# A change to a kernel

A Trainium2 kernel in Tile. Each change is traced through the code before it is run; then its result is given, and at the end why.

## The inputs

From the reference program:

~~~python
D_MODEL = 2048
BATCH = 1
SEQ = 512
DEPTH = 1
N_MIXERS = 4
Q_BLOCK = 128
EPS = 1e-6
FOX_HEADS = 16
FOX_HEAD_DIM = D_MODEL // FOX_HEADS
LRU_WIDTH = 2688
LRU_BLOCKS = 16
LRU_BLOCK_DIM = LRU_WIDTH // LRU_BLOCKS
CONV_WIDTH = 4
LRU_C = 8.0
SB_HEADS = 16
SB_HEAD_DIM = D_MODEL // SB_HEADS
MLSTM_HEADS = 4
MLSTM_QK_DIM = D_MODEL // 2 // MLSTM_HEADS
MLSTM_V_DIM = D_MODEL // MLSTM_HEADS
MLSTM_CHUNK = 64
MLSTM_M_INIT = -1e30
D_FF = 4 * D_MODEL
kernel_name = 'interleaved_fox_rglru_stickbreak_mlstm_trunk'
_drawn_inputs = setup_inputs
def setup_inputs(seed: int = 0) -> dict:
    key = jax.random.key(seed)
    ks = jax.random.split(key, 24)
    n0, n1, n2, n3 = _n_of(0), _n_of(1), _n_of(2), _n_of(3)
    D, W, NB, bd = D_MODEL, LRU_WIDTH, LRU_BLOCKS, LRU_BLOCK_DIM
    x = jax.random.normal(ks[0], (BATCH, SEQ, D), jnp.float32)
    norm_g = 1.0 + 0.02 * jax.random.normal(ks[1], (DEPTH, 4, D), jnp.float32)
    mlp_w1 = _dense(ks[2], (DEPTH, D, D_FF), D)
    mlp_w2 = _dense(ks[3], (DEPTH, D_FF, D), D_FF)
    fox_w_in = _dense(ks[4], (n0, D, 3 * D + FOX_HEADS), D)
    fox_b_f = 3.0 + 0.1 * jax.random.normal(ks[5], (n0, FOX_HEADS), jnp.float32)
    fox_w_out = _dense(ks[6], (n0, D, D), D)
    lru_w_in = _dense(ks[7], (n1, D, 2 * W), D)
    lru_conv_w = _dense(ks[8], (n1, CONV_WIDTH, W), CONV_WIDTH)
    lru_conv_b = 0.01 * jax.random.normal(ks[9], (n1, W), jnp.float32)
    lru_w_r = _dense(ks[10], (n1, NB, bd, bd), bd)
    lru_b_r = 0.01 * jax.random.normal(ks[11], (n1, W), jnp.float32)
    lru_w_i = _dense(ks[12], (n1, NB, bd, bd), bd)
    lru_b_i = 0.01 * jax.random.normal(ks[13], (n1, W), jnp.float32)
    a_c = jax.random.uniform(ks[14], (n1, W), jnp.float32, minval=0.9, maxval=0.999)
    p = a_c ** (1.0 / LRU_C)
    lru_lambda = jnp.log(p) - jnp.log1p(-p)
    lru_w_out = _dense(ks[15], (n1, W, D), W)
    sb_w_in = _dense(ks[16], (n2, D, 3 * D), D)
    sb_w_out = _dense(ks[17], (n2, D, D), D)
    mlstm_w_in = _dense(ks[18], (n3, D, 3 * D + 2 * MLSTM_HEADS), D)
    mlstm_b_if = jnp.stack([-1.0 + 0.1 * jax.random.normal(ks[19], (n3, MLSTM_HEADS), jnp.float32),
                            3.0 + 0.1 * jax.random.normal(ks[20], (n3, MLSTM_HEADS), jnp.float32)], axis=1)
    mlstm_head_g = 1.0 + 0.02 * jax.random.normal(ks[21], (n3, D), jnp.float32)
    mlstm_w_out = _dense(ks[22], (n3, D, D), D)
    return {'x': x, 'norm_g': norm_g, 'mlp_w1': mlp_w1, 'mlp_w2': mlp_w2,
            'fox_w_in': fox_w_in, 'fox_b_f': fox_b_f, 'fox_w_out': fox_w_out,
            'lru_w_in': lru_w_in, 'lru_conv_w': lru_conv_w, 'lru_conv_b': lru_conv_b,
            'lru_w_r': lru_w_r, 'lru_b_r': lru_b_r, 'lru_w_i': lru_w_i, 'lru_b_i': lru_b_i,
            'lru_lambda': lru_lambda, 'lru_w_out': lru_w_out,
            'sb_w_in': sb_w_in, 'sb_w_out': sb_w_out,
            'mlstm_w_in': mlstm_w_in, 'mlstm_b_if': mlstm_b_if, 'mlstm_head_g': mlstm_head_g,
            'mlstm_w_out': mlstm_w_out}
def setup_inputs(seed=0):
    import zlib
    import numpy as np
    out = dict(_drawn_inputs(seed))
    spreads = {}
    factors = {}
    for name, (base, spread) in spreads.items():
        noise = np.random.default_rng([zlib.crc32(name.encode()), seed]).standard_normal(out[name].shape)
        drawn = base * np.exp(spread * noise) if base else spread * noise
        out[name] = __import__('jax').numpy.asarray(drawn.astype(out[name].dtype))
    for name, factor in factors.items():
        out[name] = (out[name] * factor).astype(out[name].dtype)
    return out
~~~

## The kernel

This version passes the check below. Parts that the changes do not touch are left out, as marked.

~~~python
import math
from contextlib import ExitStack
import concourse.bass as bass
import concourse.tile as tile
from concourse import mybir
from concourse.masks import make_identity
from concourse._compat import with_exitstack
F32 = mybir.dt.float32
F32R = mybir.dt.float32r
AF = mybir.ActivationFunctionType
ALU = mybir.AluOpType
AX = mybir.AxisListType
P = 128
S = 512
D = 2048
H = 16
DFF = 8192
KT = D // P
FT = DFF // P
# ... lines 20 to 46 stand in the diff
            if between:
                between(i)
            nc.sync.dma_start(raw[:, c], src[:, c])
            nc.scalar.copy(hi[:, c], raw[:, c])
            nc.vector.tensor_tensor(out=lo[:, c], in0=raw[:, c], in1=f32(hi[:, c]), op=ALU.subtract)
        return hi, lo
    def mm3(o, a, b, start, stop):
        nc.tensor.matmul(o, a[0], b[0], start=start, stop=False)
        nc.tensor.matmul(o, a[0], b[1], start=False, stop=False)
# ... lines 56 to 63 stand in the diff
        nc.vector.tensor_scalar(out=s, in0=s, scalar1=0.25 / D, scalar2=0.25 * EPS, op0=ALU.mult, op1=ALU.add)
        return s
    def rsqrt_mean(r, last, part, pool, n, name):
        v = pool.tile([P, n], F32, tag=f"rs_v{n}", name=f"v_{name}", bufs=2)
        y = pool.tile([P, n], F32, tag=f"rs_y{n}", name=f"y_{name}", bufs=2)
        nc.vector.scalar_tensor_tensor(out=v, in0=last, scalar=0.25 / D, in1=part, op0=ALU.mult, op1=ALU.add)
        if n == 1:
            nc.scalar.activation(y, last, AF.Sqrt, bias=part, scale=0.25 / D)
        else:
            nc.scalar.activation(y, v, AF.Sqrt)
        nc.vector.reciprocal(r, y)
        nc.vector.tensor_tensor(out=v, in0=v, in1=r, op=ALU.mult)
        nc.vector.tensor_tensor(out=v, in0=v, in1=y, op=ALU.add)
        nc.vector.reciprocal(r, v)
    def to_row(col, pool, name):
        ps = psum_att(f"row_{name}")
        for t in range(TT):
            dg = pool.tile([P, P], F32, tag="dg", name=f"dg_{name}_{t}", bufs=2)
            nc.vector.tensor_scalar(out=dg, in0=ident, scalar1=col[:, t:t + 1], scalar2=None, op0=ALU.mult)
            nc.tensor.matmul(ps[:, t * P:(t + 1) * P], ones, dg, start=True, stop=True)
        return ps
    ones = cpool.tile([P, P], F32, name="ones")
    nc.vector.memset(ones, 1.0)
    gc = cpool.tile([P, 2, KT], F32, name="gc")
    nc.scalar.dma_start(gc, gcol)
    bft = cpool.tile([H, 1], F32, name="bft")
# ... lines 90 to 97 stand in the diff
        nc.scalar.activation(t, ones[:, 0:1], AF.Sqrt)
    load_sqrt()
    warm = psum_att("warm")
    for i in range(WARM):
        nc.tensor.matmul(warm[:, 0:P], ones, ones, start=True, stop=True)
# ... lines 103 to 109 stand in the diff
        rq = vp.tile([P, S], F32, name="rq")
        cum = vp.tile([H, S], F32, name="cum")
        xg = []
        def v_units(g, before=None):
            pv = [psum_acc(f"pv_{g}_{t}") for t in range(TT)]
            def unit(kb):
                def go():
                    if before:
                        w = load_split(wv[g, kb], f"v{g}_{kb}", 2, lambda i: before(2 * kb + i))
                    else:
                        w = load_split(wv[g, kb], f"v{g}_{kb}")
                    for kk in range(2):
                        k = 2 * kb + kk
                        b = [z[:, kk * 512:(kk + 1) * 512] for z in w]
                        for t in range(TT):
                            a = [z[:, t * P:(t + 1) * P] for z in xg[k]]
                            mm3(pv[t], a, b, k == 0, k == KT - 1)
                return go
# ... lines 128 to 135 stand in the diff
                    vs.append((vh, vl))
                v32 = vp.tile([P, 512], F32, tag="v32", name=f"v32_{g}")
                nc.scalar.activation(v32, pv[TT - 1], AF.Copy, scale=r0col[:, TT - 1:TT])
                return vs, v32
            return [unit(kb) for kb in range(8)], evac
        with ExitStack() as st:
            sp = st.enter_context(tc.tile_pool(name="sp", bufs=2))
# ... lines 143 to 145 left out
            def prep_x(k):
                xr = sp.tile([P, S], F32, tag="xr", name=f"xr_{k}", bufs=4)
                nc.sync.dma_start(xr, xT[:, k, :])
                ah, al = act_pair()
# ... lines 150 to 160 left out
                else:
                    sq = sp.tile([P, S], F32, tag="sq", name=f"sq_{k}")
# ... lines 163 to 193 left out
            nc.vector.tensor_scalar(out=u, in0=e, scalar1=1.0, scalar2=None, op0=ALU.add)
            lnu = small("lnu")
            nc.scalar.activation(lnu, u, AF.Ln)
            nc.vector.scalar_tensor_tensor(out=e, in0=u, scalar=-1.0, in1=e, op0=ALU.add, op1=ALU.subtract)
            nc.vector.tensor_tensor(out=lnu, in0=lnu, in1=e, op=ALU.subtract)
            nc.vector.scalar_tensor_tensor(out=z, in0=z, scalar=0.0, in1=lnu, op0=ALU.min, op1=ALU.subtract)
# ... lines 200 to 206 stand in the diff
                def go():
                    src = wq if which == "q" else wk
                    if hb == 0:
                        res["p" + which] = psum_acc(f"p{which}_{h}")
                    ps = res["p" + which]
                    w = load_split(src[h, :, hb * 1024:(hb + 1) * 1024], f"{which}{h}_{hb}")
                    for kk in range(8):
                        k = hb * 8 + kk
                        a = [zz[:, kk * P:(kk + 1) * P] for zz in w]
# ... lines 216 to 223 stand in the diff
                        res[which] = (th, tl)
                        res[which + "32"] = t
                return go
            return [unit("q", 0), unit("q", 1), unit("k", 0), unit("k", 1)], res
        def attention(h, res, vs, v32):
            hl = h % 4
            lg, pts = [], []
            def scores():
# ... lines 232 to 235 left out
                for i in range(TT):
                    n = (i + 1) * P
                    ps = psum_att(f"s_{h}_{i}")
# ... lines 239 to 253 left out
            def turn():
                for j in range(TT):
                    n = S - j * P
                    ps = psum_att(f"t_{h}_{j}")
                    for i in range(j, TT):
                        nc.tensor.transpose(ps[:, (i - j) * P:(i - j + 1) * P], lg[i][:, j * P:(j + 1) * P], ident)
                    if j == TT - 1:
                        t = ap_.tile([P, P], F32, tag="pt3", name=f"pt3_{h}")
# ... lines 262 to 269 stand in the diff
            def values():
                ps = psum_att(f"o_{h}")
                c = slice(hl * P, (hl + 1) * P)
# ... lines 273 to 281 stand in the diff
            units, res = proj(h)
            if h % 4 == 0 and h > 0:
                vu, evac_v = v_units(h // 4)
                for n, u in enumerate(vu):
# ... lines 286 to 294 left out
            for n, u in enumerate(units):
# ... lines 296 to 300 left out
                elif pending and n == 3:
                    pending[2]()
                elif h == 0 and n == 2:
                    pcc = psum_att("pcc")
                    for t in range(TT):
                        nc.tensor.transpose(pcc[:, t * H:(t + 1) * H], cum[:, t * P:(t + 1) * P], ident[:H, :H])
                    nc.vector.tensor_copy(ccol, pcc[:, 0:TT * H].rearrange("p (t h) -> p t h", t=TT))
# ... lines 308 to 316 stand in the diff
            w = load_split(wo[c, kb], f"o{c}_{kb}")
            for kk in range(2):
                h = 2 * kb + kk
                if o_hl[h] is None:
                    split_o(h)
                b = [zz[:, kk * 512:(kk + 1) * 512] for zz in w]
                for t in ts:
                    mm3(py[t], [zz[:, t * P:(t + 1) * P] for zz in o_hl[h]], b, h == 0, h == H - 1)
        for kb in range(8):
            out_unit(py0, 0, kb)
            if kb == 0:
                pending[0]()
            elif kb == 2:
                pending[1]()
# ... lines 331 to 550 stand in the diff
    from concourse.bass_utils import run_bass_kernel_spmd
    a = {n: np.asarray(v) for n, v in inputs.items()}
    x = a["x"][0]
    w_in = a["fox_w_in"][0]
    def by_column(w):
        n = w.shape[1] // P
# ... lines 557 to 563 stand in the diff
        "wq": by_column(w_in[:, :D]),
        "wk": by_column(w_in[:, D:2 * D]),
# ... lines 566 to 573 stand in the diff
    }
    arrays = {n: np.ascontiguousarray(v) for n, v in arrays.items()}
    nc = bacc.Bacc("TRN2", target_bir_lowering=False, num_devices=1)
    aps = {n: nc.dram_tensor(f"in_{n}", v.shape, mybir.dt.from_np(v.dtype), kind="ExternalInput").ap() for n, v in arrays.items()}
    out = nc.dram_tensor("out_y", (S, D), F32, kind="ExternalOutput").ap()
    with tile.TileContext(nc) as tc:
        fox_layer(tc, *aps.values(), out)
    r = run_bass_kernel_spmd(nc, [{f"in_{n}": v for n, v in arrays.items()}], core_ids=[0])
    return r.results[0]["out_y"].reshape(1, S, D)
~~~

## The check

Each version is built for the chip and then run in the instruction-level simulator with its race detector on. The run must end, and the outputs must be finite and agree with the reference within bounds. A version can fail by a data race, a semaphore race, a deadlock, NaN or inf, wrong values, a read of memory that it has not written, or a refusal by the build. The simulator fills memory that was never written with NaN and refuses most reads of bytes that still belong to an earlier tile. Tile gives a tile its slot at its first write; tiles of one tag take their slots in the order in which the code first writes them, while other ready work may be reordered; a deadlock over slots is found when the kernel is built. The race detector takes semaphore waits and drains, with what follows from them, as order. Queue order serves between TensorE's matmuls and transposes, except in the row-tile case below; on another engine it does not order a compute instruction's write after an earlier compute instruction's read, whatever the distance. It also counts as data races, when nothing orders them, two engines on one PSUM bank and 32-partition quadrant, reads included; two matmuls from different row tiles of one tiling mode into one bank and quadrant; and two Pool instructions in which different Q7 cores both read or both write the same 16 partitions, the cores being counted from each operand's start partition. A wait on an engine's compute instruction covers its earlier compute instructions. Most reads of SBUF or PSUM bytes last written under another tensor's name are refused, padding included.

## Change 1, to the kernel above

~~~diff
--- before.py
+++ after.py
@@ -20,27 +20,44 @@
 TT = S // P
 NC = D // 512
 NPLACE = KT + 2
+SLOT = 7 * 256
+NRING = 8
+WBASE = NRING * 2 * SLOT
+NCOL = WBASE + 4 * SLOT
+ABASE = NPLACE * 1024
+NPAIR = FT // 2
+NSTR = NPAIR - 2
+CHUNK = 6
 WARM = 9
 EPS = 1e-6
 NEG = -3.0e38
 @with_exitstack
-def fox_layer(ctx, tc, xT, x, wq, wk, wv, wf, wo, w1, w2, gcol, grow, bf, out):
+def fox_layer(ctx, tc, xT, x, wq, wk, wv, wf, wo, w1p, w1s, w2s, w2p, gcol, grow, bf, out):
     nc = tc.nc
-    wpool = ctx.enter_context(tc.tile_pool(name="wpool", bufs=4))
     cpool = ctx.enter_context(tc.tile_pool(name="cpool", bufs=1))
+    wpool = ctx.enter_context(tc.tile_pool(name="wpool", bufs=3))
     ps_acc = ctx.enter_context(tc.tile_pool(name="ps_acc", bufs=4, space=bass.MemoryType.PSUM))
     ps_att = ctx.enter_context(tc.tile_pool(name="ps_att", bufs=4, space=bass.MemoryType.PSUM))
     dpool = ctx.enter_context(tc.tile_pool(name="dpool", bufs=1, space=bass.MemoryType.DRAM))
+    opr = cpool.tile([P, NCOL], F32R, name="opr")
     def psum_acc(name):
         return ps_acc.tile([P, 512], F32, tag="acc", name=name)
     def psum_att(name):
         return ps_att.tile([P, 512], F32, tag="att", name=name)
+    bank = [0]
+    def psum(name):
+        bank[0] += 1
+        return psum_acc(name) if bank[0] % 8 in (1, 2, 3, 4) else psum_att(name)
     def f32(ap):
         return ap.bitcast(F32)
+    def raw_tile(name):
+        return wpool.tile([P, 2048], F32, tag="raw", name=name)
+    wplace = [-1]
     def load_split(src, name, pieces=1, between=None):
-        raw = wpool.tile([P, 1024], F32, tag="raw", name=f"raw_{name}", bufs=3)
-        hi = wpool.tile([P, 1024], F32R, tag="whi", name=f"whi_{name}")
-        lo = wpool.tile([P, 1024], F32R, tag="wlo", name=f"wlo_{name}")
+        wplace[0] += 1
+        at = WBASE + wplace[0] % 3 * 2048
+        raw = raw_tile(f"raw_{name}")
+        hi, lo = opr[:, at:at + 1024], opr[:, at + 1024:at + 2048]
         n = 1024 // pieces
         for i in range(pieces):
             c = slice(i * n, (i + 1) * n)
@@ -56,8 +73,10 @@
         nc.tensor.matmul(o, a[1], b[0], start=False, stop=stop)
     def act_pair():
         place[0] += 1
-        i = place[0] % NPLACE
-        return acth[:, i, :], actl[:, i, :]
+        i = place[0] % NPLACE * 1024
+        return opr[:, i:i + 512], opr[:, i + 512:i + 1024]
+    def att_op(at, n):
+        return opr[:, ABASE + at:ABASE + at + n], opr[:, ABASE + at + n:ABASE + at + 2 * n]
     def part_mean(ssq, n, pool, name):
         s = pool.tile([P, n], F32, tag=f"pm_{n}", name=f"s_{name}", bufs=2)
         nc.vector.tensor_reduce(s, ssq, axis=AX.X, op=ALU.add)
@@ -90,8 +109,6 @@
     nc.gpsimd.dma_start(bft, bf)
     ident = cpool.tile([P, P], F32, name="ident")
     make_identity(nc, ident)
-    acth = cpool.tile([P, NPLACE, 512], F32R, name="acth")
-    actl = cpool.tile([P, NPLACE, 512], F32R, name="actl")
     place = [-1]
     def load_sqrt():
         t = cpool.tile([P, 1], F32, tag="sqt", name="sqt")
@@ -103,7 +120,7 @@
     r0col = cpool.tile([P, TT], F32, name="r0col")
     ccol = cpool.tile([P, TT, H], F32, name="ccol")
     cumd = dpool.tile([H, S], F32, name="cumd")
-    vpool = ctx.enter_context(tc.tile_pool(name="vpool", bufs=1))
+    od = dpool.tile([H, P, S], F32, name="od")
     with ExitStack() as att:
         vp = att.enter_context(tc.tile_pool(name="vp", bufs=1))
         rrow = vp.tile([P, S], F32, name="rrow")
@@ -128,8 +145,7 @@
             def evac():
                 vs = []
                 for t in range(TT):
-                    vh = vp.tile([P, 512], F32R, tag=f"vh{t}", name=f"vh_{g}_{t}")
-                    vl = vp.tile([P, 512], F32R, tag=f"vl{t}", name=f"vl_{g}_{t}")
+                    vh, vl = att_op(1024 * t, 512)
                     r = r0col[:, t:t + 1]
                     nc.scalar.activation(vh, pv[t], AF.Copy, scale=r)
                     nc.vector.scalar_tensor_tensor(out=vl, in0=pv[t], scalar=r, in1=f32(vh), op0=ALU.mult, op1=ALU.subtract)
@@ -200,7 +216,6 @@
             nc.vector.tensor_tensor_scan(out=cum, data0=ones[:H, 0:1].to_broadcast([H, S]), data1=z, initial=0.0, op0=ALU.mult, op1=ALU.add)
             nc.gpsimd.dma_start(cumd, cum)
         ap_ = att.enter_context(tc.tile_pool(name="ap_", bufs=1))
-        att32 = [None] * H
         def proj(h):
             res = {}
             def unit(which, hb):
@@ -216,8 +231,7 @@
                         mm3(ps, a, xg[k], k == 0, k == KT - 1)
                     if hb == 1:
                         t = ap_.tile([P, S], F32, tag=which + "32", name=f"{which}32_{h}")
-                        th = ap_.tile([P, S], F32R, tag=which + "h", name=f"{which}h_{h}")
-                        tl = ap_.tile([P, S], F32R, tag=which + "l", name=f"{which}l_{h}")
+                        th, tl = att_op(4096 if which == "q" else 5120, S)
                         nc.vector.tensor_tensor(out=t, in0=ps, in1=rq if which == "q" else rrow, op=ALU.mult)
                         nc.scalar.copy(th, t)
                         nc.vector.tensor_tensor(out=tl, in0=t, in1=f32(th), op=ALU.subtract)
@@ -262,8 +276,7 @@
                         nc.scalar.copy(t, ps[:, :n])
                         pts.append(t)
                     else:
-                        th = ap_.tile([P, n], F32R, tag=f"pth{j}", name=f"pth_{h}_{j}")
-                        tl = ap_.tile([P, n], F32R, tag=f"ptl{j}", name=f"ptl_{h}_{j}")
+                        th, tl = att_op(6144 + (0, 1024, 1792)[j], n)
                         nc.scalar.copy(th, ps[:, :n])
                         nc.vector.tensor_tensor(out=tl, in0=ps[:, :n], in1=f32(th), op=ALU.subtract)
                         pts.append((th, tl))
@@ -273,9 +286,9 @@
                 for j in range(TT - 1):
                     mm3(ps[:, j * P:], [vv[:, c] for vv in vs[j]], pts[j], j == 0, False)
                 nc.tensor.matmul(ps[:, (TT - 1) * P:], v32[:, c], pts[TT - 1], start=False, stop=True)
-                o = vpool.tile([P, S], F32, tag="yg", name=f"o32_{h}", bufs=H)
+                o = ap_.tile([P, S], F32, tag="o32", name=f"o32_{h}", bufs=4)
                 nc.scalar.copy(o, ps)
-                att32[h] = o
+                nc.sync.dma_start(od[h], o)
             return scores, turn, values
         pending = None
         for h in range(H):
@@ -308,9 +321,11 @@
             pending = attention(h, res, *vcur)
         o_hl = [None] * H
         def split_o(h):
+            o = ap_.tile([P, S], F32, tag="o32", name=f"o_{h}", bufs=4)
+            nc.sync.dma_start(o, od[h])
             ah, al = act_pair()
-            nc.scalar.copy(ah, att32[h])
-            nc.vector.tensor_tensor(out=al, in0=att32[h], in1=f32(ah), op=ALU.subtract)
+            nc.scalar.copy(ah, o)
+            nc.vector.tensor_tensor(out=al, in0=o, in1=f32(ah), op=ALU.subtract)
             o_hl[h] = (ah, al)
         py0 = [psum_acc(f"py_0_{t}") for t in range(TT)]
         def out_unit(py, c, kb, ts=range(TT)):
@@ -331,220 +346,341 @@
             elif kb == 4:
                 pending[2]()
                 load_sqrt()
-    mp = ctx.enter_context(tc.tile_pool(name="mp", bufs=1, reuse_waits="tile"))
-    g1b = mp.tile([P, D], F32, tag="gb", name="g1b")
-    nc.gpsimd.dma_start(g1b, grow[0, :].partition_broadcast(P))
+    AOF = [1, 6, 0, 4, 3, 5, 2]
+    def t8_combine(z):
+        nc.vector.tensor_tensor(out=z[:, 4:6], in0=z[:, 1:3], in1=z[:, 0:1].to_broadcast([P, 2, 256]), op=ALU.add)
+        nc.vector.scalar_tensor_tensor(out=z[:, 6], in0=z[:, 4], scalar=-1.0, in1=z[:, 2], op0=ALU.mult, op1=ALU.subtract)
+        nc.vector.tensor_tensor(out=z[:, 7], in0=z[:, 3], in1=z[:, 6], op=ALU.subtract)
+    def split7(z, at):
+        hi, lo = slots(at, 7), slots(at + SLOT, 7)
+        nc.scalar.copy(hi, z[:, 1:8])
+        nc.vector.tensor_tensor(out=lo, in0=z[:, 1:8], in1=f32(hi), op=ALU.subtract)
+        return hi, lo
+    def slots(at, n):
+        return opr[:, at:at + n * 256].rearrange("p (n c) -> p n c", c=256)
+    tplace = [0]
+    def load_seven(src, name):
+        raw = raw_tile(f"raw_{name}").rearrange("p (n c) -> p n c", c=256)
+        nc.sync.dma_start(raw[:, 0:4], src)
+        t8_combine(raw)
+        tplace[0] += 1
+        return split7(raw, WBASE + tplace[0] % 2 * 2 * SLOT)
+    def mm3b(o, a, b, start, stop):
+        nc.tensor.matmul(o, a[0], b[0], start=start, stop=False, skip_group_check=True)
+        nc.tensor.matmul(o, a[0], b[1], start=False, stop=False, skip_group_check=True)
+        nc.tensor.matmul(o, a[1], b[0], start=False, stop=stop, skip_group_check=True)
+    RA = 8 * 10 * 256
+    def xop(p, i):
+        if i < 2:
+            at, step = RA + p * 1024 + i * 256, 512
+        else:
+            at, step = p * 2560 + (i - 2) * 256, 1280
+        return opr[:, at:at + 256], opr[:, at + step:at + step + 256]
     ssq = cpool.tile([P, TT, NC], F32, name="ssq")
-    yg, xt = {}, {}
-    def evac_y(py, c, ts):
-        cs = slice(c * 512, (c + 1) * 512)
-        for t in ts:
-            junk = mp.tile([P, 512], F32, tag="junk", name=f"jy_{c}_{t}", bufs=2)
-            nc.scalar.activation(junk, py[t], AF.Square, accum_out=ssq[:, t, c:c + 1])
-            y = vpool.tile([P, 512], F32, tag="yg", name=f"yg_{c}_{t}", bufs=16)
-            nc.vector.tensor_tensor(out=y, in0=py[t], in1=g1b[:, cs], op=ALU.mult)
-            yg[t, c] = y
-    def load_x(c):
+    ssx = cpool.tile([P, TT, NC], F32, name="ssx")
+    r1 = cpool.tile([P, TT], F32, name="r1")
+    r2 = cpool.tile([P, TT], F32, name="r2")
+    x2d = dpool.tile([P, TT, D], F32, name="x2d")
+    hd = dpool.tile([NPAIR, P, 1024], F32, name="hd")
+    md = dpool.tile([4, P, 7, 512], F32, name="md")
+    halves = [range(0, TT // 2), range(TT // 2, TT)]
+    ph = []
+    with ExitStack() as trs:
+        tr = trs.enter_context(tc.tile_pool(name="tr", bufs=1, reuse_waits="tile"))
+        ybig = {}
+        for t in (2, 3, 0, 1):
+            for cc in range(2):
+                tag = "yg1" if t >= 2 else "yg0"
+                ybig[t, cc] = tr.tile([P, 1024], F32, tag=tag, name=f"yg_{t}_{cc}", bufs=4)
+        yg = {(t, c): ybig[t, c // 2][:, c % 2 * 512:(c % 2 + 1) * 512] for t in range(TT) for c in range(NC)}
+        g1 = {}
+        def load_g1(c):
+            g1[c] = tr.tile([P, 512], F32, tag="g1", name=f"g1_{c}", bufs=2)
+            nc.gpsimd.dma_start(g1[c], grow[0, c * 512:(c + 1) * 512].partition_broadcast(P))
+        def evac_y(py, c, ts):
+            for t in ts:
+                nc.vector.tensor_tensor(out=yg[t, c], in0=py[t], in1=g1[c], op=ALU.mult)
+                nc.scalar.activation(py[t], py[t], AF.Square, accum_out=ssq[:, t, c:c + 1])
+        def norm1(hf):
+            ts = slice(2 * hf, 2 * hf + 2)
+            rsqrt_mean(r1[:, ts], ssq[:, ts, NC - 1], part1[:, ts], cpool, 2, f"r1_{hf}")
+        def residual(hf, c, on_pool):
+            for t in halves[hf]:
+                xx = tr.tile([P, 512], F32, tag="xt", name=f"xt_{c}_{t}", bufs=2)
+                cs = slice(c * 512, (c + 1) * 512)
+                nc.gpsimd.dma_start(xx, x[t * P:(t + 1) * P, cs])
+                y, r = yg[t, c], r1[:, t:t + 1]
+                if on_pool:
+                    nc.gpsimd.tensor_scalar(out=y, in0=y, scalar1=r, scalar2=None, op0=ALU.mult)
+                    nc.gpsimd.tensor_tensor(out=y, in0=y, in1=xx, op=ALU.add)
+                else:
+                    nc.vector.scalar_tensor_tensor(out=y, in0=y, scalar=r, in1=xx, op0=ALU.mult, op1=ALU.add)
+                nc.sync.dma_start(x2d[:, t, cs], y)
+                nc.scalar.activation(xx, y, AF.Square, accum_out=ssx[:, t, c:c + 1])
+        def norm2(hf):
+            ts = slice(2 * hf, 2 * hf + 2)
+            part = part_mean(ssx[:, ts, 0:NC - 1], 2, cpool, f"r2_{hf}")
+            rsqrt_mean(r2[:, ts], ssx[:, ts, NC - 1], part, cpool, 2, f"r2_{hf}")
+            for c in (0, 2, 1, 3):
+                for t in halves[hf]:
+                    nc.scalar.activation(yg[t, c], yg[t, c], AF.Copy, scale=r2[:, t:t + 1])
+        def turn(hf, p):
+            ps = psum_att(f"xT_{hf}_{p}")
+            for i, k in enumerate((p + 8, p)):
+                for n, t in enumerate(halves[hf]):
+                    nc.tensor.transpose(ps[:, 256 * i + n * P:256 * i + (n + 1) * P], yg[t, k // 4][:, k % 4 * P:(k % 4 + 1) * P], ident)
+            if hf == 0:
+                for i, k in enumerate((p + 8, p)):
+                    hi, lo = xop(p, i)
+                    g = gc[:, 1, k:k + 1]
+                    src = ps[:, 256 * i:256 * (i + 1)]
+                    nc.scalar.activation(hi, src, AF.Copy, scale=g)
+                    nc.vector.scalar_tensor_tensor(out=lo, in0=src, scalar=g, in1=f32(hi), op0=ALU.mult, op1=ALU.subtract)
+                return None
+            x4 = tr.tile([P, 1024], F32, tag="yg0", name=f"x4_{p}", bufs=4)
+            for i, k in enumerate((p + 8, p)):
+                nc.scalar.activation(x4[:, 512 + 256 * i:768 + 256 * i], ps[:, 256 * i:256 * (i + 1)], AF.Copy, scale=gc[:, 1, k:k + 1])
+            at = p * 2560
+            nc.scalar.copy(opr[:, at:at + 512], x4[:, 512:1024])
+            nc.vector.tensor_tensor(out=opr[:, at + 1280:at + 1792], in0=x4[:, 512:1024], in1=f32(opr[:, at:at + 512]), op=ALU.subtract)
+            return x4
+        def mix(p, x4):
+            at = RA + p * 1024
+            z = x4.rearrange("p (n c) -> p n c", c=256)
+            nc.vector.tensor_tensor(out=x4[:, 0:512], in0=f32(opr[:, at:at + 512]), in1=f32(opr[:, at + 512:at + 1024]), op=ALU.add)
+            m4 = tr.tile([P, 1024], F32, tag="yg0", name=f"m4_{p}", bufs=4)
+            m = m4.rearrange("p (n c) -> p n c", c=256)
+            nc.vector.tensor_tensor(out=m[:, 0:2], in0=z[:, 1:3], in1=z[:, 3:4].to_broadcast([P, 2, 256]), op=ALU.subtract)
+            nc.vector.tensor_tensor(out=m[:, 2], in0=m[:, 1], in1=z[:, 1], op=ALU.add)
+            nc.vector.tensor_tensor(out=m[:, 3], in0=z[:, 0], in1=m[:, 2], op=ALU.subtract)
+            hi, lo = opr[:, p * 2560 + 256:p * 2560 + 1280], opr[:, p * 2560 + 1536:p * 2560 + 2560]
+            nc.scalar.copy(hi, m4)
+            nc.vector.tensor_tensor(out=lo, in0=m4, in1=f32(hi), op=ALU.subtract)
+        load_g1(0)
+        evac_y(py0, 0, range(TT))
+        for c in range(1, NC - 1):
+            load_g1(c)
+            py = [psum_acc(f"py_{c}_{t}") for t in range(TT)]
+            for kb in range(8):
+                out_unit(py, c, kb)
+            evac_y(py, c, range(TT))
+        part1 = part_mean(ssq[:, :, 0:NC - 1], TT, cpool, "r1")
+        load_g1(NC - 1)
+        py = [psum_acc(f"py_{NC - 1}_{t}") for t in range(TT)]
+        for hf in range(2):
+            for kb in range(8):
+                out_unit(py, NC - 1, kb, halves[hf])
+                if hf == 1:
+                    if kb == 0:
+                        norm1(0)
+                        for c in range(NC):
+                            residual(0, c, c % 2 == 1)
+                        norm2(0)
+                    if kb >= 6:
+                        for p in range(4 * kb - 24, 4 * kb - 20):
+                            turn(0, p)
+            evac_y(py, NC - 1, halves[hf])
+        ph = [psum_acc(f"ph_{f}") for f in range(4)]
+        def plain(hf, p):
+            w = load_split(w1p[p], f"a{hf}_{p}")
+            cols = slice(256 * hf, 256 * (hf + 1))
+            for kh in range(2):
+                if hf == 0:
+                    b = xop(p, 1 - kh)
+                else:
+                    at = p * 2560 + (256 if kh == 0 else 0)
+                    b = opr[:, at:at + 256], opr[:, at + 1280:at + 1536]
+                for f in range(4):
+                    a = [zz[:, kh * 512 + f * P:kh * 512 + (f + 1) * P] for zz in w]
+                    mm3(ph[f][:, cols], a, b, p == 0 and kh == 0, p == 7 and kh == 1)
+        for p in range(8):
+            plain(0, p)
+            if p == 0:
+                norm1(1)
+                for c in range(NC):
+                    residual(1, c, c == 1)
+                norm2(1)
+        x4 = {}
+        for p in range(3):
+            x4[p] = turn(1, p)
+        for p in range(8):
+            plain(1, p)
+            if p + 3 < 8:
+                x4[p + 3] = turn(1, p + 3)
+            mix(p, x4[p])
+    with ExitStack() as w1s_:
+        w1pool = w1s_.enter_context(tc.tile_pool(name="w1pool", bufs=2, reuse_waits="tile"))
+        def square(h4, src, n):
+            if src is not None:
+                nc.scalar.activation(h4, src, AF.Relu)
+            nc.scalar.activation(h4, h4, AF.Square)
+            nc.gpsimd.dma_start(hd[n], h4)
+        for n in range(2):
+            h4 = w1pool.tile([P, 1024], F32, tag="h4", name=f"h4_{n}")
+            for fh in range(2):
+                for hf, i in enumerate(((2, 0), (1, 3))[fh]):
+                    nc.scalar.activation(h4[:, i * 256:(i + 1) * 256], ph[2 * n + fh][:, hf * 256:(hf + 1) * 256], AF.Relu)
+            square(h4, None, n)
+        WHERE = [(0, 0), (3, 1), (1, 1), (0, 1), (2, 0), (1, 0), (3, 0)]
+        FIRST = {0: 0, 1: 2, 2: 4, 3: 1}
+        def evac_seven(b, n):
+            ev = w1pool.tile([P, 7, 256], F32, tag="ev", name=f"ev_{n}")
+            s1 = w1pool.tile([P, 1, 256], F32, tag="s1", name=f"s1_{n}")
+            h4 = w1pool.tile([P, 1024], F32, tag="h4", name=f"h4_{n}")
+            two = [z.rearrange("p (n c) -> p n c", c=256) for z in b]
+            nc.scalar.copy(s1[:, 0], b[0][:, 0:256])
+            nc.vector.tensor_tensor(out=ev[:, 0:6:5], in0=two[1], in1=s1.to_broadcast([P, 2, 256]), op=ALU.add)
+            nc.vector.tensor_tensor(out=ev[:, 1], in0=b[2][:, 0:256], in1=ev[:, 0], op=ALU.add)
+            nc.vector.scalar_tensor_tensor(out=ev[:, 2:7:4], in0=two[0][:, 1:2].to_broadcast([P, 2, 256]), scalar=-1.0, in1=ev[:, 0:2],
+                                           op0=ALU.mult, op1=ALU.subtract)
+            nc.vector.tensor_tensor(out=ev[:, 3:5], in0=two[3], in1=ev[:, 1:3], op=ALU.add)
+            square(h4, ev[:, 3:7].rearrange("p n c -> p (n c)"), n)
+        for n in range(2, NPAIR):
+            b = [(psum_acc if n % 2 else psum_att)(f"ps_{n}_{i}") for i in range(4)]
+            for g in range(4):
+                w = load_seven(w1s[n - 2, g], f"a{n}_{g}")
+                for j in range(7):
+                    bi, part = WHERE[j]
+                    for kk in range(2):
+                        p = 2 * g + kk
+                        mm3b(b[bi][:, part * 256:(part + 1) * 256], [zz[:, j, kk * P:(kk + 1) * P] for zz in w], xop(p, AOF[j]),
+                             p == 0 and FIRST[bi] == j, p == 7)
+            evac_seven(b, n)
+    def load_h(pool, n):
+        h8 = pool.tile([P, 8, 256], F32, tag="h8", name=f"h8_{n}", bufs=2)
+        nc.gpsimd.dma_start(h8[:, 0:4], hd[n].rearrange("p (n c) -> p n c", c=256))
+        nc.vector.tensor_tensor(out=h8[:, 4:6], in0=h8[:, 2:4], in1=h8[:, 0:1].to_broadcast([P, 2, 256]), op=ALU.subtract)
+        nc.vector.tensor_tensor(out=h8[:, 6], in0=h8[:, 5], in1=h8[:, 2], op=ALU.add)
+        nc.vector.tensor_tensor(out=h8[:, 7], in0=h8[:, 1], in1=h8[:, 6], op=ALU.subtract)
+        return split7(h8, n % NRING * 2 * SLOT)
+    NCHUNK = NSTR // CHUNK
+    hops = {}
+    bank[0] = 4
+    wlast, hlast = {}, {}
+    def last_w(i):
+        raw = raw_tile(f"raw_z{i}")
+        nc.sync.dma_start(raw[:, 0:1024], w2p[i // 2, i % 2])
+        hi, lo = opr[:, i * 2048:i * 2048 + 1024], opr[:, i * 2048 + 1024:i * 2048 + 2048]
+        nc.scalar.copy(hi, raw[:, 0:1024])
+        nc.vector.tensor_tensor(out=lo, in0=raw[:, 0:1024], in1=f32(hi), op=ALU.subtract)
+        for kk in range(2):
+            wlast[i // 2, 2 * (i % 2) + kk] = [z[:, kk * 512:(kk + 1) * 512] for z in (hi, lo)]
+    with ExitStack() as w2s_:
+        w2pool = w2s_.enter_context(tc.tile_pool(name="w2pool", bufs=2, reuse_waits="tile"))
+        def last_h(i):
+            n = NSTR + i
+            raw = w2pool.tile([P, 2048], F32, tag="h8", name=f"hz_{i}", bufs=2)
+            nc.gpsimd.dma_start(raw[:, 0:1024], hd[n])
+            at = 6 * 2 * SLOT + i * 2048
+            hi, lo = opr[:, at:at + 1024], opr[:, at + 1024:at + 2048]
+            nc.scalar.copy(hi, raw[:, 0:1024])
+            nc.vector.tensor_tensor(out=lo, in0=raw[:, 0:1024], in1=f32(hi), op=ALU.subtract)
+            for fh in range(2):
+                for hf, m in enumerate(((2, 0), (1, 3))[fh]):
+                    hlast[2 * i + fh, hf] = [z[:, m * 256:(m + 1) * 256] for z in (hi, lo)]
+        def want(n):
+            if n < NSTR:
+                hops[n] = load_h(w2pool, n)
+        for n in range(3):
+            want(n)
+        for ci in range(NCHUNK):
+            n0 = ci * CHUNK
+            for cp in range(4):
+                po = []
+                for k in range(CHUNK):
+                    n = n0 + k
+                    w = load_seven(w2s[n, cp], f"b{n}_{cp}")
+                    for j in range(7):
+                        if k == 0:
+                            po.append(psum(f"po_{ci}_{cp}_{j}"))
+                        for t in range(2):
+                            mm3b(po[j][:, t * 256:(t + 1) * 256], [zz[:, AOF[j], t * P:(t + 1) * P] for zz in hops[n]], [zz[:, j] for zz in w],
+                                 k == 0 and t == 0, k == CHUNK - 1)
+                    if ci == 0 and cp == 0 and k < 3:
+                        want(n + 3)
+                    elif ci > 0 and cp == 0 and k in (0, 2):
+                        want(n0 + 4 + k // 2)
+                    if cp in (1, 2) and k == 2:
+                        want(n0 + CHUNK + cp - 1)
+                    if cp == 3 and k in (2, 4):
+                        want(n0 + CHUNK + 1 + k // 2)
+                    if ci == NCHUNK - 1:
+                        if cp in (1, 2) and k == 2:
+                            last_h(cp - 1)
+                        if cp == 3 and k > 0:
+                            for i in range((k - 1) * 8 // 5, k * 8 // 5):
+                                last_w(i)
+                for j in range(7):
+                    st = w2pool.tile([P, 512], F32, tag="st", name=f"st_{ci}_{cp}_{j}", bufs=4)
+                    nc.scalar.copy(st, po[j])
+                    if ci == 0:
+                        nc.gpsimd.dma_start(md[cp, :, j], st)
+                    else:
+                        nc.gpsimd.dma_start(md[cp, :, j], st, accum_op=ALU.add)
+    with ExitStack() as es_:
+        ep = es_.enter_context(tc.tile_pool(name="ep", bufs=1, reuse_waits="tile"))
+        acc = [ep.tile([P, TT, 2, 256], F32, tag=f"acc{cp}", name=f"acc{cp}") for cp in range(4)]
+        g3b = ep.tile([P, 2, 4, 256], F32, tag="g3", name="g3b")
+        nc.gpsimd.dma_start(g3b.rearrange("p a b c -> p (a b c)"), grow[1, :].partition_broadcast(P))
+        def gather(cp):
+            ma = raw_tile(f"ma_{cp}").rearrange("p (n c) -> p n c", c=512)
+            mb = raw_tile(f"mb_{cp}").rearrange("p (n c) -> p n c", c=512)
+            nc.sync.dma_start(ma, md[cp, :, 0:4])
+            nc.sync.dma_start(mb[:, 0:3], md[cp, :, 4:7])
+            p1, p3, p2, p5 = [ma[:, i] for i in range(4)]
+            p7, p6, p4 = [mb[:, i] for i in range(3)]
+            def two(z):
+                return z.rearrange("p (t c) -> p t c", c=256)
+            def y(hf, ch):
+                return acc[cp][:, 2 * hf:2 * hf + 2, ch]
+            nc.vector.tensor_tensor(out=p6, in0=p1, in1=p6, op=ALU.add)
+            nc.vector.tensor_tensor(out=y(0, 0), in0=two(p1), in1=two(p2), op=ALU.add)
+            nc.vector.tensor_tensor(out=p3, in0=p3, in1=p5, op=ALU.subtract)
+            nc.vector.tensor_tensor(out=y(0, 1), in0=two(p3), in1=two(p6), op=ALU.subtract)
+            nc.vector.tensor_tensor(out=p7, in0=p6, in1=p7, op=ALU.add)
+            nc.vector.tensor_tensor(out=y(1, 0), in0=two(p7), in1=two(p4), op=ALU.add)
+            nc.vector.scalar_tensor_tensor(out=y(1, 1), in0=two(p5), scalar=-1.0, in1=two(p7), op0=ALU.mult, op1=ALU.subtract)
+        for cp in range(4):
+            gather(cp)
+        r3 = cpool.tile([P, TT], F32, name="r3")
+        ssq3 = cpool.tile([P, TT, 5], F32, name="ssq3")
+        x2 = {}
+        def reload(t):
+            x2[t] = raw_tile(f"x2_{t}")
+            nc.sync.dma_start(x2[t], x2d[:, t])
+        for t in range(TT - 1):
+            reload(t)
         for t in range(TT):
-            xx = mp.tile([P, 512], F32, tag="xt", name=f"xt_{c}_{t}", bufs=16)
-            nc.gpsimd.dma_start(xx, x[t * P:(t + 1) * P, c * 512:(c + 1) * 512])
-            xt[t, c] = xx
-    load_x(0)
-    evac_y(py0, 0, range(TT))
-    for c in range(1, NC - 1):
-        load_x(c)
-        py = [psum_acc(f"py_{c}_{t}") for t in range(TT)]
-        for kb in range(8):
-            out_unit(py, c, kb)
-        evac_y(py, c, range(TT))
-    load_x(NC - 1)
-    r1 = cpool.tile([P, TT], F32, name="r1")
-    x2d = dpool.tile([P, TT, D], F32, name="x2d")
-    xg2 = [act_pair() for _ in range(KT)]
-    part1 = part_mean(ssq[:, :, 0:NC - 1], TT, cpool, "r1")
-    halves = [range(0, TT // 2), range(TT // 2, TT)]
-    def norm1(hf):
-        ts = slice(2 * hf, 2 * hf + 2)
-        rsqrt_mean(r1[:, ts], ssq[:, ts, NC - 1], part1[:, ts], cpool, 2, f"r1_{hf}")
-    def residual(hf, c, on_pool):
-        for t in halves[hf]:
-            y, r = yg[t, c], r1[:, t:t + 1]
-            if on_pool:
-                nc.gpsimd.tensor_scalar(out=y, in0=y, scalar1=r, scalar2=None, op0=ALU.mult)
-                nc.gpsimd.tensor_tensor(out=xt[t, c], in0=y, in1=xt[t, c], op=ALU.add)
-            else:
-                nc.vector.scalar_tensor_tensor(out=xt[t, c], in0=y, scalar=r, in1=xt[t, c], op0=ALU.mult, op1=ALU.add)
-    def turn_pair(hf, p):
-        ps = psum_att(f"xT_{hf}_{p}")
-        cols = slice(256 * hf, 256 * (hf + 1))
-        for i in range(2):
-            kk = 2 * (p % 2) + i
-            for n, t in enumerate(halves[hf]):
-                nc.tensor.transpose(ps[:, 256 * i + n * P:256 * i + (n + 1) * P], xt[t, p // 2][:, kk * P:(kk + 1) * P], ident)
-        for i in range(2):
-            k = 2 * p + i
-            ah, al = xg2[k]
-            g = gc[:, 1, k:k + 1]
-            src = ps[:, 256 * i:256 * (i + 1)]
-            nc.scalar.activation(ah[:, cols], src, AF.Copy, scale=g)
-            nc.vector.scalar_tensor_tensor(out=al[:, cols], in0=src, scalar=g, in1=f32(ah[:, cols]), op0=ALU.mult, op1=ALU.subtract)
-    py = [psum_acc(f"py_{NC - 1}_{t}") for t in range(TT)]
-    pair = 0
-    for hf in range(2):
-        for kb in range(8):
-            out_unit(py, NC - 1, kb, halves[hf])
-            if hf == 1:
-                if kb == 0:
-                    norm1(0)
-                    for c in range(NC):
-                        residual(0, c, c >= 2)
-                while pair < 8 and kb >= 2 + pair * 6 // 8:
-                    turn_pair(0, pair)
-                    pair += 1
-        evac_y(py, NC - 1, halves[hf])
-    r2 = cpool.tile([P, TT], F32, name="r2")
-    r2row = mp.tile([P, S], F32, name="r2row")
-    def squares(c):
-        for t in range(TT):
-            junk = mp.tile([P, 512], F32, tag="junk", name=f"jx_{c}_{t}", bufs=2)
-            nc.scalar.activation(junk, xt[t, c], AF.Square, accum_out=ssq[:, t, c:c + 1])
-    NCH = FT // 4
-    def w1_block(ci, f, hb):
-        return load_split(w1[4 * ci + f, :, hb * 1024:(hb + 1) * 1024], f"a{ci}_{f}_{hb}")
-    def w1_mm(ps, w, hb, cols=slice(0, S), between=None):
-        for kk in range(8):
-            k = hb * 8 + kk
-            mm3(ps[:, cols], [zz[:, kk * P:(kk + 1) * P] for zz in w], [zz[:, cols] for zz in xg2[k]], k == 0, k == KT - 1)
-            if between:
-                between(k)
-    def w1_evac(ps, ci, f):
-        a = mp.tile([P, S], F32, tag="junk", name=f"a_{ci}_{f}", bufs=2)
-        sq = mp.tile([P, S], F32, tag="sqh", name=f"sqh_{ci}_{f}", bufs=2)
-        hh = mp.tile([P, S], F32R, tag="xt", name=f"hh_{ci}_{f}", bufs=16)
-        hl = mp.tile([P, S], F32R, tag="xt", name=f"hl_{ci}_{f}", bufs=16)
-        nc.vector.scalar_tensor_tensor(out=a, in0=ps, scalar=0.0, in1=r2row, op0=ALU.max, op1=ALU.mult)
-        nc.scalar.activation(sq, a, AF.Square)
-        nc.scalar.copy(hh, sq)
-        nc.vector.tensor_tensor(out=hl, in0=sq, in1=f32(hh), op=ALU.subtract)
-        return hh, hl
-    def w1_tile(ci, f):
-        ps = psum_acc(f"ph_{ci}_{f}")
-        for hb in range(2):
-            w1_mm(ps, w1_block(ci, f, hb), hb)
-        return ps
-    def w1_chunk(ci):
-        return [w1_evac(w1_tile(ci, f), ci, f) for f in range(4)]
-    def first_chunk():
-        ph = [psum_acc(f"ph_0_{f}") for f in range(2)]
-        early, late = slice(0, 256), slice(256, 512)
-        w = {}
-        def turn_late(k):
-            if k % 2 == 1:
-                turn_pair(1, k // 2)
-        for f in range(2):
-            for hb in range(2):
-                w[f, hb] = w1_block(0, f, hb)
-                if f == 0 and hb == 0:
-                    norm1(1)
-                    for c in range(NC):
-                        residual(1, c, c == 3)
-                w1_mm(ph[f], w[f, hb], hb, early, turn_late if f == 1 else None)
-        for f in range(2):
-            for hb in range(2):
-                w1_mm(ph[f], w[f, hb], hb, late)
-                squares(2 * f + hb)
-        for c in range(NC):
-            for t in range(TT):
-                nc.sync.dma_start(x2d[:, t, c * 512:(c + 1) * 512], xt[t, c])
-        part2 = part_mean(ssq[:, :, 0:NC - 1], TT, cpool, "r2")
-        rsqrt_mean(r2, ssq[:, :, NC - 1], part2, cpool, TT, "r2")
-        ph.append(w1_tile(0, 2))
-        nc.scalar.copy(r2row, to_row(r2, mp, "r2"))
-        hs = [w1_evac(ph[f], 0, f) for f in range(3)]
-        hs.append(w1_evac(w1_tile(0, 3), 0, 3))
-        return hs
-    acc = {}
-    def w2_chunk(ci, hs):
-        for c in range(NC):
-            po = [psum_att(f"po_{ci}_{c}_{t}") for t in range(TT)]
-            for kb in range(2):
-                w = load_split(w2[ci, c, kb], f"b{ci}_{c}_{kb}")
-                for t in range(TT):
-                    for kk in range(2):
-                        f = 2 * kb + kk
-                        mm3(po[t], [zz[:, t * P:(t + 1) * P] for zz in hs[f]], [zz[:, kk * 512:(kk + 1) * 512] for zz in w], f == 0, f == 3)
-            for t in range(TT):
-                if ci == 0:
-                    acc[t, c] = vpool.tile([P, 512], F32, tag="yg", name=f"acc_{c}_{t}", bufs=16)
-                    nc.vector.tensor_copy(acc[t, c], po[t])
+            pieces = [(cp, 0, 2) for cp in range(4)] if t < TT - 1 else [(cp, 0, 2) for cp in range(3)] + [(3, 0, 1), (3, 1, 2)]
+            n = len(pieces)
+            ys = []
+            for i, (cp, c0, c1) in enumerate(pieces):
+                w = (c1 - c0) * 256
+                po = psum(f"pz_{t}_{i}")
+                for f in range(4):
+                    a = [zz[:, t % 2 * P:(t % 2 + 1) * P] for zz in hlast[f, t // 2]]
+                    mm3(po[:, :w], a, [zz[:, c0 * 256:c1 * 256] for zz in wlast[cp, f]], f == 0, f == 3)
+                pv = po[:, :w].rearrange("p (n c) -> p n c", c=256)
+                y = acc[cp][:, t, c0:c1]
+                nc.vector.tensor_tensor(out=y, in0=pv, in1=y, op=ALU.add)
+                nc.scalar.activation(pv, y, AF.Square, accum_out=ssq3[:, t, i:i + 1])
+                g = g3b[:, c0:c1, cp]
+                if i < n - 1:
+                    nc.gpsimd.tensor_tensor(out=y, in0=y, in1=g, op=ALU.mult)
                 else:
-                    nc.vector.tensor_tensor(out=acc[t, c], in0=po[t], in1=acc[t, c], op=ALU.add)
-    prev = first_chunk()
-    for ci in range(1, NCH):
-        cur = w1_chunk(ci)
-        w2_chunk(ci - 1, prev)
-        prev = cur
-    g3b = mp.tile([P, D], F32, tag="gb", name="g3b")
-    nc.gpsimd.dma_start(g3b, grow[1, :].partition_broadcast(P))
-    wlast = {}
-    for c in range(NC):
-        for kb in range(2):
-            raw = wpool.tile([P, 1024], F32, tag="raw", name=f"raw_z{c}_{kb}", bufs=3)
-            nc.sync.dma_start(raw, w2[NCH - 1, c, kb])
-            for kk in range(2):
-                hi, lo = act_pair()
-                r = raw[:, kk * 512:(kk + 1) * 512]
-                nc.scalar.copy(hi, r)
-                nc.vector.tensor_tensor(out=lo, in0=r, in1=f32(hi), op=ALU.subtract)
-                wlast[2 * kb + kk, c] = (hi, lo)
-    r3 = cpool.tile([P, TT], F32, name="r3")
-    x2 = {}
-    def reload(t):
-        for hc in range(2):
-            cs = slice(hc * 1024, (hc + 1) * 1024)
-            if t % 3 == 0:
-                xx = wpool.tile([P, 1024], F32, tag="raw", name=f"x2_{t}_{hc}", bufs=3)
-                nc.sync.dma_start(xx, x2d[:, t, cs])
-                both = [xx[:, :512], xx[:, 512:]]
-            else:
-                both = [mp.tile([P, 512], F32, tag="xt", name=f"x2_{t}_{2 * hc + i}", bufs=16) for i in range(2)]
-                for i in range(2):
-                    nc.sync.dma_start(both[i], x2d[:, t, (2 * hc + i) * 512:(2 * hc + i + 1) * 512])
-            x2[t, 2 * hc], x2[t, 2 * hc + 1] = both
-    for t in range(TT - 1):
-        reload(t)
-    ssq3 = cpool.tile([P, TT, NC + 1], F32, name="ssq3")
-    for t in range(TT):
-        tp = slice(t * P, (t + 1) * P)
-        pieces = [(c, 0, 512) for c in range(NC)] if t < TT - 1 else [(c, 0, 512) for c in range(NC - 1)] + [(NC - 1, 0, 256), (NC - 1, 256, 512)]
-        n = len(pieces)
-        ys = []
-        for i, (c, c0, c1) in enumerate(pieces):
-            w = c1 - c0
-            po = psum_att(f"pz_{t}_{i}")
-            for f in range(4):
-                mm3(po[:, :w], [zz[:, tp] for zz in prev[f]], [zz[:, c0:c1] for zz in wlast[f, c]], f == 0, f == 3)
-            y = acc[t, c][:, c0:c1]
-            g = g3b[:, c * 512 + c0:c * 512 + c1]
-            nc.vector.tensor_tensor(out=y, in0=po[:, :w], in1=y, op=ALU.add)
-            junk = mp.tile([P, 512], F32, tag="junk", name=f"jz_{t}_{i}", bufs=2)
-            nc.scalar.activation(junk[:, :w], y, AF.Square, accum_out=ssq3[:, t, i:i + 1])
-            if i < n - 1:
-                nc.gpsimd.tensor_tensor(out=y, in0=y, in1=g, op=ALU.mult)
-            else:
-                z = mp.tile([P, 512], F32, tag="sqh", name=f"z_{t}", bufs=2)
-                nc.vector.tensor_tensor(out=z[:, :w], in0=y, in1=g, op=ALU.mult)
-                y = z[:, :w]
-            ys.append(y)
-            if i == n - 2:
-                part3 = part_mean(ssq3[:, t:t + 1, 0:n - 1], 1, cpool, f"r3_{t}")
-        r = r3[:, t:t + 1]
-        rsqrt_mean(r, ssq3[:, t, n - 1:n], part3, cpool, 1, f"r3_{t}")
-        for (c, c0, c1), y in reversed(list(zip(pieces, ys))):
-            nc.vector.scalar_tensor_tensor(out=y, in0=y, scalar=r, in1=x2[t, c][:, c0:c1], op0=ALU.mult, op1=ALU.add)
-            nc.sync.dma_start(out[tp, c * 512 + c0:c * 512 + c1], y)
-        if t == 0:
-            reload(TT - 1)
+                    nc.vector.tensor_tensor(out=y, in0=y, in1=g, op=ALU.mult)
+                if i == n - 2:
+                    part3 = part_mean(ssq3[:, t:t + 1, 0:n - 1], 1, cpool, f"r3_{t}")
+            r = r3[:, t:t + 1]
+            rsqrt_mean(r, ssq3[:, t, n - 1:n], part3, cpool, 1, f"r3_{t}")
+            o4 = out[t * P:(t + 1) * P, :].rearrange("p (a b c) -> p a b c", a=2, b=4)
+            x4 = x2[t].rearrange("p (a b c) -> p a b c", a=2, b=4)
+            for cp, c0, c1 in reversed(pieces):
+                y = acc[cp][:, t, c0:c1]
+                nc.vector.scalar_tensor_tensor(out=y, in0=y, scalar=r, in1=x4[:, c0:c1, cp], op0=ALU.mult, op1=ALU.add)
+                nc.sync.dma_start(o4[:, c0:c1, cp], y)
+            if t == 0:
+                reload(TT - 1)
 def kernel(**inputs):
     import numpy as np
     import concourse.bacc as bacc
@@ -557,7 +693,10 @@
         return w.reshape(KT, P, n, P).transpose(2, 1, 0, 3).reshape(n, P, KT * P)
     def by_row(w, n):
         return w.reshape(n, 2, P, NC, 512).transpose(3, 0, 2, 1, 4).reshape(NC, n, P, 1024)
+    def by_sevens(w):
+        return w.reshape(w.shape[:3] + (4, 256))[:, :, :, [1, 0, 3, 2]]
     g = a["norm_g"][0]
+    w1, w2 = a["mlp_w1"][0], a["mlp_w2"][0]
     arrays = {
         "xT": x.reshape(S, KT, P).transpose(2, 1, 0),
         "x": x,
@@ -566,8 +705,10 @@
         "wv": by_row(w_in[:, 2 * D:3 * D], KT // 2),
         "wf": w_in[:, 3 * D:].reshape(KT, P, H).transpose(1, 0, 2),
         "wo": by_row(a["fox_w_out"][0], KT // 2),
-        "w1": by_column(a["mlp_w1"][0]),
-        "w2": by_row(a["mlp_w2"][0], FT // 2).reshape(NC, FT // 4, 2, P, 1024).transpose(1, 0, 2, 3, 4),
+        "w1p": w1[:, :512].reshape(2, 8, P, 512).transpose(1, 2, 0, 3).reshape(8, P, 1024),
+        "w1s": by_sevens(w1.reshape(2, 4, 2, P, NPAIR, 2, P).transpose(4, 1, 3, 0, 5, 2, 6)[2:]),
+        "w2s": by_sevens(w2.reshape(NPAIR, 2, P, 2, 4, 256).transpose(0, 4, 2, 1, 3, 5)[:NSTR]),
+        "w2p": w2[NSTR * 256:].reshape(2, 2, P, 2, 4, 256).transpose(4, 0, 2, 1, 3, 5).reshape(4, 2, P, 1024),
         "gcol": np.stack([g[0], g[2]]).reshape(2, KT, P).transpose(2, 0, 1),
         "grow": np.stack([g[1], g[3]]),
         "bf": a["fox_b_f"][0].reshape(H, 1),
~~~

### Trace

1. Hunks, in order.
- Constants: SLOT = 1792, WBASE = 28672, NCOL = 35840, ABASE = 18432.
- Pools: `cpool` opens first, `wpool` has 3 bufs, and `opr` is one F32R tile. `raw` widens to 2048 columns.
- `load_split`, `act_pair` and `att_op` become column ranges of `opr`.
- The v, q, k and pth operands move into `opr`.
- Head outputs go through DRAM tile `od` with SBUF tag `o32`, 4 bufs.
- New `tr` pool: tags `yg1` (4), `yg0` (4), `g1` (2), `xt` (2). It holds the out projection, the norms, `turn`, `mix` and `plain`.
- `w1pool`: tags `ev`, `s1`, `h4`, for seven-product sums over `w1s`. `w2pool`: tags `h8`, `st`, accumulating into DRAM `md`.
- `ep`: tags `acc0` to `acc3` and `g3`, for the last two pairs and the final norm.
- Host arrays `w1p`, `w1s`, `w2s`, `w2p`.

2. Do the ranges of `opr` stay inside NCOL? `load_split` places end at 28672 + 3·2048 = 34816, and the sevens end at 28672 + 4·1792 = 35840. Attention takes v at 0..4096, q at 4096..5120, k at 5120..6144, and pth at 6144, 7168 and 7936 with widths 1024, 768 and 512. It ends at 18432 + 8448 = 26880, below WBASE. `xop` with i < 2 ends at 20480 + 8192 = 28672, and with i ≥ 2 at 8·2560 = 20480. No range is exceeded.

3. Space in the largest phases. `opr` is 143360 B and `raw` 3·8192 = 24576, together 167936. `tr` adds 8·4096 + 2·2048 + 2·2048 = 40960, giving 208896. Against about 208 KiB this leaves about 3,900 for `cpool`. Printed `cpool` tiles:
- ones 512, ident 512, gc 128, ccol 256;
- bft, sqt, r0col, r1, r2 and r3 at 32 each, 192;
- ssq and ssx 128, ssq3 96;
- pm tags for n = 4, 2, 1 with two bufs, 192;
- rs tags for n = 1 and 2, 4 tags with two bufs, 256.

The sum is 2272. Some tiles may stand in the lines left out (the gate weight would be 1024 B), and 3296 would still fit. `ep` is 4·8192 + 8192 = 40960, the same as `tr`. The printed lines give no overflow.

4. Does `split_o` use `ap_` after that pool closes? It runs only when `o_hl[h] is None`, and `out_unit(py0, 0, kb)` for kb 0..7, inside `att`, covers h 0..15. Later calls find all entries set. `od[15]` is written by `pending[2]()` after kb = 4 and read at kb = 7, so program order is write then read. Tag `o32` gets o_0..o_9 in code order, then o32_15, and each tile is freed after its own copy, store or split. That tag does not block.

5. Does `turn(0, p)` overwrite head operands still in use? `o_hl` takes places 16, 17, 0..13, which are columns 16384..18432 and 0..14336. `turn(0, p)` writes 20480..28672, disjoint from both. The attention operands there had their last read in h = 15, and the same tile `opr` records it.

6. Indices of `plain`. `w1p` puts kh = 0 at k = p and kh = 1 at k = p + 8. `xop(p, 1 - kh)` gives place 1 (k = p), then place 0 (k = p + 8), matching `enumerate((p + 8, p))`. For hf = 1, the first 256 columns at p·2560 hold k = p + 8 and the next hold k = p, and the reads use +256 for kh = 0. These agree. In bank `ph[f]` the hf = 0 group stops before the hf = 1 group starts. The Trainium skill's PSUM page says a `first_mm` clears bits, not data, so the finished half survives.

7. `evac_y` now squares in place: `nc.scalar.activation(py[t], py[t], ...)`. Its output is 4-byte fp32 in PSUM, legal for ScalarE. It follows the VectorE read of the same bank, and Tile orders that pair.

8. Slots of tag `yg0`. `for t in (2, 3, 0, 1)` gives t = 2, 3 the tag `yg1` and t = 0, 1 the tag `yg0`: two tiles each, so four tiles fill the four `yg0` slots. Their last readers are the transposes of `turn(0, p)`, after which all four come free. Three `x4` tiles, p = 0, 1, 2, then take slots through `x4[p] = turn(1, p)`, each first written by `nc.scalar.activation(x4[:, 512 + 256 * i:...` inside `turn`.

9. First trip of the last loop, p = 0. `plain(1, 0)` takes no `yg0` slot. `if p + 3 < 8: x4[p + 3] = turn(1, p + 3)` writes x4_3, the fourth slot. Live now are x4_0, x4_1, x4_2 and x4_3. Then `mix(0, x4[0])` creates `m4 = tr.tile([P, 1024], F32, tag="yg0", name=f"m4_{p}", bufs=4)`, a fifth tile of the tag.

10. Can any of the four be free before m4_0's first write? That write is `out=m[:, 0:2], in0=z[:, 1:3], in1=z[:, 3:4]...`, and `z` is a view of x4_0, so x4_0 is live in the very instruction. `in1=z[:, 1]` and `in0=z[:, 0]` read it again afterwards. x4_1, x4_2 and x4_3 are last read in `mix(1)`, `mix(2)` and `mix(3)`, whose own first writes to m4_1 and later come after m4_0 in the tag's order.

11. Could reordering save it, with m4_0 taking its slot ahead of x4_3? First writes within one tag go in code order, and x4_3 stands before m4_0. Could x4_3 use a slot outside these four? Every `yg0` call states bufs=4, and `yg1` is another tag. `reuse_waits="tile"` could affect how a reuse is waited for, but adds no slot. So m4_0 waits for the release of x4_0, and that release waits for instructions that need m4_0: a cycle on every schedule.

12. The remaining places, briefly. `w1pool` tags have two bufs, with one tile of each per n. In `w2pool`, `st` is freed by its DMA and `h8` by `split7`, or by the copy and subtract in `last_h`. `psum` alternates four `acc` and four `att` tiles over seven sums per cp, each freed after its copy. In the final part three `raw` tiles hold x2_0..x2_2, and x2_3 is written after t = 0's last use. The accumulating DMAs to `md` are issued from GpSimd, which the DMA rules require. None of these blocks earlier than step 9.

13. Weighing. Arithmetic, ranges and the printed space close. The one fault is a slot shortage in tag `yg0`: four `x4` tiles live when `m4_0` needs a place, with its own source among them. It is certain and met while the kernel is scheduled, before any instruction runs. The forecast is a deadlock found by the build.

Verdict before the run: it deadlocks (chance of passing: 4 in 100).

### Result

The version deadlocked.

~~~text
DeadlockException: Deadlock detected!
Tile m4_0_6232 (needed by I-6233, InstTensorTensor from kernel.py::453) is waiting for a slot of tag 'yg0' of pool 'tr' (bufs=4); all of that tag's slots are held by x4_0_6168, x4_1_6178, x4_2_6188, x4_3_6226.
Tile raw_a2_2_6643 (needed by I-6644, InstDMACopy from kernel.py::364) is waiting for a slot of tag 'raw' of pool 'wpool' (bufs=3); all of that tag's slots are held by raw_a1_7_6488, raw_a2_0_6545, raw_a2_1_6594.
If the tiles on a line above must be live at the same time, raise bufs= for their tag or give some of them another tag.
  line 720, in kernel: with tile.TileContext(nc) as tc:
~~~

## Trying a fix

Steps 8 to 11 found it: m4_0_6232, needed by I-6233, meets four yg0 slots held by x4_0_6168 to x4_3_6226. The raw_a2_2_6643 line likely follows from that. The repair here writes m4_0 before x4_3, so mix(p) moves ahead of turn(1, p + 3); no space is added.

~~~diff
--- before.py
+++ after.py
@@ -506,7 +506,7 @@
         for p in range(8):
             plain(1, p)
+            mix(p, x4[p])
             if p + 3 < 8:
                 x4[p + 3] = turn(1, p + 3)
-            mix(p, x4[p])
     with ExitStack() as w1s_:
         w1pool = w1s_.enter_context(tc.tile_pool(name="w1pool", bufs=2, reuse_waits="tile"))
~~~

At most three x4 tiles and one m4 tile are now live, which four slots hold. Mix p releases x4_p and m4_p before x4_(p+3) is needed, and turn(1, p + 3) still precedes plain(1, p + 3). The columns that the two write are disjoint, and the space total is unchanged. The risk left is a second fault in the later pools or the left-out lines, such as the narrow space margin; passing is likelier than not. Chance of passing: 84 in 100.

The patched version passed the check.

The run confirms that the build now places each `m4` before the next `x4` and that the results agree with the reference; the patched version was not run on a chip. The patch cures the fault and keeps the lead of three turns. It gives up issuing `turn(1, p + 3)` ahead of `mix(p, x4[p])`. The pass shows that no second fault was waiting behind this one in the build or in the simulator. That the `raw` line followed from the stall is borne out, since `raw` keeps three slots.

## Why change 1 failed

The deciding rule is that a tile takes its slot at its first write, in code order within a tag, and holds it until its last use, read or write, has finished. A tile derived from another of the same tag therefore needs a slot while its source still has one. Before the change, `turn_pair` wrote its operands from PSUM straight into `xg2`, so that step took no SBUF slot of a shared tag.

On a chip. The build stops while the instructions are being ordered, so no program exists and nothing reaches a chip.

The trace in hindsight. Steps 8 to 11 decided it, and they hold. Step 3 left about 3,900 B for `cpool` and could only allow for tiles in left-out lines; the patched version, with the same byte total in `tr`, settles that the space suffices. Its pass also settles, for the simulator, the in-place PSUM square of step 7 and the other tags of step 12. Step 12 did not foresee the `raw` line.

To carry over. When a software-pipelined loop draws a source tile and its derived tile from one tag, count the tiles of that tag that are still to be read at the derived tile's first write; if they fill `bufs`, and none of them can be released before that write, the build deadlocks.
